# A change to a kernel

A Trainium2 kernel in raw Bass. Each change is traced through the code before it is run; then its result is given, and at the end why.

## The inputs

From the reference program:

~~~python
D_MODEL = 1024
BATCH = 1
SEQ = 2048
DEPTH = 2
RET_HEADS = 4
RET_QK_DIM = 64
RET_V_DIM = 128
RET_CHUNK = 128
MLA_HEADS = 4
MLA_Q_RANK = 384
MLA_KV_RANK = 256
MLA_NOPE_DIM = 128
MLA_ROPE_DIM = 64
MLA_V_DIM = 128
ATTN_BLOCK = 128
ROPE_DIM = 64
ROPE_BASE = 10000.0
CONV_WIDTH = D_MODEL
CONV_KERNEL = 31
EPS = 1e-6
RET_WIDTH = RET_HEADS * RET_V_DIM
MLA_WIDTH = MLA_HEADS * MLA_V_DIM
MIX_WIDTH = RET_WIDTH + MLA_WIDTH
EV_SPLITS = (RET_HEADS * RET_QK_DIM, RET_HEADS * RET_QK_DIM, RET_WIDTH, RET_WIDTH,
             MLA_Q_RANK, MLA_KV_RANK, MLA_ROPE_DIM, MLA_WIDTH)
EV_IN_WIDTH = 2 * RET_HEADS * RET_QK_DIM + 2 * RET_WIDTH + MLA_Q_RANK + MLA_KV_RANK + MLA_ROPE_DIM + MLA_WIDTH
OD_IN_WIDTH = 3 * CONV_WIDTH
N_EVEN = (DEPTH + 1) // 2
N_ODD = DEPTH // 2
kernel_name = 'hybrid_retention_mla_conformer_encoder'
~~~

The reference program's inputs, by name, type and shape:

~~~text
x: float32 [1, 2048, 1024]
c: float32 [1, 1024]
positions: int32 [1, 2048]
ada_w: float32 [2, 1024, 3072]
ada_b: float32 [2, 3072]
pre_g: float32 [2, 1024]
post_g: float32 [2, 1024]
ev_w_in: float32 [1, 1024, 2752]
ev_dec_f: float32 [1, 4]
ev_dec_b: float32 [1, 4]
ev_q_norm_g: float32 [1, 384]
ev_w_uq: float32 [1, 384, 768]
ev_kv_norm_g: float32 [1, 256]
ev_w_ukv: float32 [1, 256, 1024]
ev_w_out: float32 [1, 1024, 1024]
od_w_in: float32 [1, 1024, 3072]
od_b_in: float32 [1, 3072]
od_dw_w: float32 [1, 31, 1024]
od_dw_b: float32 [1, 1024]
od_ln_g: float32 [1, 1024]
od_ln_b: float32 [1, 1024]
od_w_out: float32 [1, 1024, 1024]
~~~

## The kernel

This version passes the check below. Parts that the changes do not touch are left out, as marked.

~~~python
import math
from contextlib import ExitStack
import concourse.bass as bass
from concourse import mybir
F32 = mybir.dt.float32
F32R = mybir.dt.float32r
I32 = mybir.dt.int32
ALU = mybir.AluOpType
ACT = mybir.ActivationFunctionType
AX = mybir.AxisListType
P = 128
D = 1024
S = 2048
# ... lines 14 to 16 left out
H = 4
DK, DV = 64, 128
QR, KVR = 384, 256
NOPE, ROPE = 128, 64
HALF = ROPE // 2
TAPS = 31
PAD = TAPS // 2
RET_COLS = 2 * H * DK + 2 * H * DV
MLA_COLS = QR + KVR + ROPE + H * DV
SCALE = float(NOPE + ROPE) ** -0.5
# ... lines 27 to 32 stand in the diff
K_KVG = K_QG + QR // P
K_END = K_KVG + KVR // P
R_GATE, R_POST, R_DEC = 0, 2 * D, 4 * D
R_END = R_DEC + 2 * H
RP_QF, RP_Q, RP_K, RP_V, RP_G, RP_ST = 0, 512, 768, 1024, 1536, 2048
RP_END = 2560
# ... lines 39 to 56 left out
def hold(eng, st, sem, value):
    eng.wait_ge(sem, value)
    if not isinstance(value, int):
        eng.sem_inc(st.held, 1)
def counters(nc, ctx):
# ... lines 62 to 65 left out
    def sem(name):
        taken.append(nc.alloc_semaphore(name=name))
        return taken[-1]
    ctx.callback(end)
    return sem
def open_store(nc, ctx, early):
    st = Store()
    def sb(name, shape, dt=F32):
        return ctx.enter_context(nc.sbuf_tensor(name, shape, dt))
    def sb_early(name, shape, dt=F32):
        return early.enter_context(nc.sbuf_tensor(name, shape, dt))
    st.const = sb("const", [P, C_FWD])
    st.cols = sb("cols", [P, K_END])
    st.silu_c = sb("silu_c", [P, KD])
# ... lines 80 to 86 stand in the diff
    st.neg_half = sb("neg_half", [P, 8])
    st.tail = sb("tail", [P, 8])
    st.lg = sb("lg", [P, 2 * H])
    st.early_at = nc.sbuf_base
    st.cos = sb_early("cos", [P, NT, HALF])
    st.sin = sb_early("sin", [P, NT, HALF])
    st.table = sb_early("table", [P, C_END - C_FWD])
    st.decay = sb_early("decay", [P, H, P])
# ... lines 95 to 97 left out
    st.h_t = dram("h_t", [NT, P, D])
    st.ret_pack = dram("ret_pack", [NT, P, RP_END])
    st.mix = dram("mix", [S, D])
    st.q_t = dram("q_t", [H, P, S])
    st.k_t = dram("k_t", [H, P, S])
    st.qr_t = dram("qr_t", [H, ROPE, S])
    st.v = dram("v", [S, H * DV])
    st.mla_gate = dram("mla_gate", [S, H * DV])
    st.x1 = dram("x1", [S, D])
    st.conv = dram("conv", [KD, P, S])
    st.odd_gate = dram("odd_gate", [KD, P, S])
    return st
def setup_room(nc, turning, spare, xn):
    su = Store()
    with ExitStack() as ctx:
        def sb(name, shape, dt=F32):
            return ctx.enter_context(nc.sbuf_tensor(name, shape, dt))
        su.late = 6
        su.on_pe = 2
        su.dec_row = sb("dec_row", [1, 2 * H])
        su.pos_i = sb("pos_i", [P, NT], I32)
        su.pos = sb("pos", [P, NT])
        su.ang, su.turns_i, su.turns, su.red, su.bit0, su.bit1 = turning
        su.low = sb("low", [P, 2 * H])
# ... lines 122 to 146 stand in the diff
    c_ready = sem("c_ready")
    mod_sum = sem("mod_sum")
    mod_turned = sem("mod_turned")
# ... lines 150 to 154 left out
    red_step = sem("red_step")
    clipped = sem("clipped")
    half_set = sem("half_set")
    dec_done = sem("dec_done")
    v_step = sem("v_step")
    e_ready = sem("e_ready")
    a_step = sem("a_step")
    ident = st.const[:, C_ID:C_ID + P]
    ones = st.const[:, C_ONE:C_ONE + P]
    w_view = w.rearrange("(k a p) n -> k p a n", p=P, a=2)
    ada_view = ada_w.rearrange("(k p) n -> k p n", p=P)
    def slot(k):
        return k if k < late else k - late + on_pe
    def sync(sp):
        def load_w(j, k, arrived):
            sp.dma_start(w_raw[:, 2 * k:2 * k + 2, j * BANK:(j + 1) * BANK],
                         w_view[k][:, :, j * BANK:(j + 1) * BANK]).then_inc(arrived, 16)
        sp.dma_start(st.cols[:], cols).then_inc(small_in, 16)
        sp.dma_start(st.const[:], const[:, 0:C_FWD]).then_inc(small_in, 16)
        sp.dma_start(xt[:, 0, :], x_pieces[0]).then_inc(x_ahead[0], 16)
        for k in range(late):
            sp.dma_start(ada[:, k, :], ada_view[k][:, 0:2 * D]).then_inc(ada_in[k], 16)
        for k in range(late, KD):
            sp.wait_ge(mod_sum, k - late + 1)
            for a in range(2):
                half = slice(a * D, (a + 1) * D)
# ... lines 181 to 183 left out
        sp.dma_start(xt[:, 1, :], x_pieces[1]).then_inc(x_ahead[1], 16)
        for j in range(1, 3):
            for k in range(KD // 2):
                load_w(j, k, w_in[j - 1][k])
    def scalar(act):
# ... lines 189 to 194 stand in the diff
        act.activation(tiny[:, 1, :], tiny[:, 0, :], ACT.Exp, scale=-1.0).then_inc(a_step, 1)
        act.wait_ge(x_ahead[0], 16)
        act.activation(xn[:], xt[:, 0, :], ACT.Square, accum_out=ssq[:, 0:1]).then_inc(ss_ready, 1)
        act.wait_ge(turn_ready, 1)
        act.activation(bit0[:], turns[:], ACT.Copy, scale=-6.28125).then_inc(bit_ready, 1)
        act.activation(bit1[:], turns[:], ACT.Copy, scale=-0.0019350051879882812).then_inc(bit_ready, 1)
# ... lines 201 to 207 stand in the diff
        act.activation(bit0[:], turns[:], ACT.Copy, scale=-3.0199159819e-07).then_inc(bit_ready, 1)
        act.wait_ge(red_step, 5)
        act.activation(st.sin[:].rearrange("p t f -> p (t f)"), red[:, 0, :], ACT.Sin)
        act.activation(st.cos[:].rearrange("p t f -> p (t f)"), red[:, 1, :], ACT.Sin).then_inc(turned_angles, 1)
    def gpsimd(pool):
        pool.memset(st.neg_half[:], -0.5).then_inc(half_set, 1)
        pool.wait_ge(pos_ready, 1)
        freq = st.table[:, C_FREQ - C_FWD:C_FREQ - C_FWD + HALF]
        pool.tensor_tensor(ang[:], su.pos[:].unsqueeze(2).broadcast_to([P, NT, HALF]),
                           freq.unsqueeze(1).broadcast_to([P, NT, HALF]), ALU.mult).then_inc(ang_ready, 1)
# ... lines 218 to 224 left out
        for i, bit in enumerate((bit1, bit0)):
# ... lines 226 to 233 left out
    def tensor(pe):
# ... lines 235 to 238 left out
        for k in range(on_pe):
# ... lines 240 to 243 left out
            if k == 0:
                pe.wait_ge(xn_ready, 1)
                for i in range(KD):
                    turned = pe.transpose(ps_h[i // 4][:, (i % 4) * P:(i % 4 + 1) * P], xn[:, i * P:(i + 1) * P], ident)
                turned.then_inc(h_turned, 1)
        mm.then_inc(mod_first, 1)
        for a in range(2):
            pe.wait_ge(mod_sum, KD - 1 + a)
            for m in range(a * KD, (a + 1) * KD):
                mm = pe.transpose(acc_ps[:, m * P:(m + 1) * P], acc[:, m * P:(m + 1) * P], ident)
                if m % 4 == 3:
                    mm.then_inc(mod_turned, 1)
    def vector(dve):
        n = [0]
        def step(ins):
            n[0] += 1
            ins.then_inc(v_step, 1)
# ... lines 261 to 273 left out
        dve.wait_ge(a_step, 1)
# ... lines 275 to 280 left out
        for c in (15, 13, 11, 9, 7, 5, 3):
            step(dve.scalar_tensor_tensor(u, u, 2.0 / c, s2, ALU.add, ALU.mult))
        step(dve.scalar_tensor_tensor(u, u, 2.0, s, ALU.add, ALU.mult))
# ... lines 284 to 290 stand in the diff
        for k in range(on_pe, late):
            dve.wait_ge(ada_in[k], 16)
            if k == on_pe:
                ins = dve.tensor_scalar(acc_ps[:], ada[:, k, :], st.silu_c[:, k:k + 1], None, ALU.mult)
            else:
                dve.wait_ge(mod_sum, k - on_pe)
                ins = dve.scalar_tensor_tensor(acc_ps[:], ada[:, k, :], st.silu_c[:, k:k + 1], acc_ps[:], ALU.mult, ALU.add)
            ins.then_inc(mod_sum, 1)
        for k in range(late, KD):
            for a in range(2):
                half = slice(a * D, (a + 1) * D)
# ... lines 302 to 312 left out
        def gains(at):
            c = slice(KD + at, KD + at + 4)
            step(dve.tensor_tensor(scale1[:, at:at + 4], mods[:, c], st.cols[:, b0 + KD + at:b0 + KD + at + 4], ALU.add))
            dve.scalar_tensor_tensor(st.gain[:, 0, at:at + 4], scale1[:, at:at + 4], 1.0, st.cols[:, K_PRE + at:K_PRE + at + 4],
# ... lines 317 to 321 left out
        dve.tensor_tensor(st.shift[:, 0, :], mods[:, 0:KD], st.cols[:, b0:b0 + KD], ALU.add)
# ... lines 323 to 326 left out
    def fold(dve):
        dve.wait_ge(a_step, 2)
        dve.tensor_scalar(st.k_w[:], st.k_w[:], float(DK) ** -0.5, None, ALU.mult)
    su.sync, su.scalar, su.gpsimd, su.tensor, su.vector, su.fold = sync, scalar, gpsimd, tensor, vector, fold
def project_retention(nc, st, su, sums, const, cols, row, positions, w, x_pieces, x, xt, xn, ps_h, w_hi, w_lo, w_raw, h_hi, h_lo,
                      pack, ahead, ada_w):
    with ExitStack() as ctx:
        def sb(name, shape, dt=F32):
            return ctx.enter_context(nc.sbuf_tensor(name, shape, dt))
        sem = counters(nc, ctx)
        ssq, ms, rstd = sums
# ... lines 338 to 345 stand in the diff
        def bank(name):
            return ctx.enter_context(nc.psum_tensor(name, [P, BANK], F32))
        ps_h0, ps_h1 = ps_h
        ps_qk, ps_v, ps_g, ps_qf, ps_t, ps_kv = [
            bank(n) for n in ("ps_qk", "ps_v", "ps_g", "ps_qf", "ps_t", "ps_kv")]
# ... lines 351 to 354 left out
        ss_ready = sem("ss_ready")
# ... lines 356 to 362 left out
        h_stored = [sem(f"h_stored{i}") for i in range(2)]
        qk_done = sem("qk_done")
        v_done = sem("v_done")
# ... lines 366 to 372 stand in the diff
        t_done = sem("t_done")
        kv_done = sem("kv_done")
        t_out = sem("t_out")
# ... lines 376 to 388 left out
        x_ahead = [sem(f"x_ahead{i}") for i in range(2)]
# ... lines 390 to 393 left out
        ident = st.const[:, C_ID:C_ID + P]
        x_tiles = x.rearrange("(n p) d -> n p d", p=P)
        gate_blocks = ada_w[:, 2 * D:3 * D].rearrange("(k p) (a n) -> k a p n", p=P, a=2)
        def rstds(pool, t, s):
            hold(pool, st, ss_ready, t + 1)
# ... lines 399 to 405 stand in the diff
        def _(sp):
            def load(t, s):
                hold(sp, st, xn_ready, t - 1)
                sp.dma_start(xt[:, s, :], x_tiles[NT - 1 - t]).then_inc(x_in[s], 16)
            def store(t, s):
                if isinstance(t, int) and t == 0:
                    sp.wait_ge(ht_first, 1)
                hold(sp, st, ht_ready, t + 1)
                sp.dma_start(st.h_t[NT - 1 - t], ht[:, s].rearrange("p k t -> p (k t)")).then_inc(h_stored[s], 16)
# ... lines 415 to 420 stand in the diff
                if not (isinstance(t, int) and t == 0):
                    hold(sp, st, gate_sum, t)
                sp.dma_start(gate_w[:], gate_blocks[pair][s]).then_inc(gate_w_in, 16)
# ... lines 424 to 443 left out
        def _(act):
            def norm(t, s, pair):
                if not (isinstance(t, int) and t < 2):
                    act.wait_ge(x_in[s], 16 * pair)
                act.activation(xn[:], xt[:, s, :], ACT.Square, accum_out=ssq[:, s:s + 1]).then_inc(ss_ready, 1)
                act.wait_ge(rstd_ready, t + 1)
                act.wait_ge(h_turned, t)
                act.activation(xn[:], xt[:, s, :], ACT.Copy, scale=rstd[:, s:s + 1]).then_inc(xn_ready, 1)
            def turn_out(t, s, pair):
# ... lines 453 to 455 left out
                for k in range(KD):
                    src = (ps_h0, ps_h1)[k // 4]
                    ins = act.activation(ht[:, s, k, :], src[:, (k % 4) * P:(k % 4 + 1) * P], ACT.Identity,
                                         scale=st.gain[:, 0, k:k + 1], bias=st.shift[:, 0, k:k + 1])
                ins.then_inc(ht_ready, 1)
# ... lines 461 to 464 left out
            def v_outs(t, s, pair):
                act.wait_ge(v_done, t + 1)
                act.wait_ge(pack_stored[s], 16 * pair)
                act.activation(pack[s][:, RP_V:RP_V + BANK], ps_v[:], ACT.Copy).then_inc(v_out, 1)
            def outs(t, s, pair):
# ... lines 470 to 477 stand in the diff
                act.activation(w_hi[:, *at], w_raw[:, *at], ACT.Copy).then_inc(hi_by_piece, 1)
            def split_w(j, k):
                at = slice(2 * k, 2 * k + 2), slice(j * BANK, (j + 1) * BANK)
                act.wait_ge(w_in[j - 1][k], 16)
                act.activation(w_hi[:, *at], w_raw[:, *at], ACT.Copy).then_inc(whi_done, 1)
# ... lines 483 to 486 left out
            for k in range(KD // 2):
                ins = act.activation(ht[:, 0, k, :], ps_h0[:, k * P:(k + 1) * P], ACT.Identity,
                                     scale=st.gain[:, 0, k:k + 1], bias=st.shift[:, 0, k:k + 1])
            ins.then_inc(ht_first, 1)
# ... lines 491 to 496 left out
            act.wait_ge(x_ahead[1], 16)
            act.wait_ge(h_turned, 1)
            act.activation(xn[:], xt[:, 1, :], ACT.Square, accum_out=ssq[:, 1:2]).then_inc(ss_ready, 1)
            split_w(1, 0)
            act.wait_ge(rstd_ready, 2)
            act.activation(xn[:], xt[:, 1, :], ACT.Copy, scale=rstd[:, 1:2]).then_inc(xn_ready, 1)
# ... lines 503 to 505 left out
                split_w(2, k)
            def step(t, s, pair):
                turn_out(t + 1, 1 - s, pair + s)
# ... lines 509 to 514 stand in the diff
            act.activation(st.decay[:], st.decay[:], ACT.Exp).then_inc(decay_exp, 1)
            with act.Fori(1, NT // 2 - 1) as j:
                for s in range(2):
                    step(2 * j + s, s, j)
# ... lines 519 to 521 left out
            v_outs(NT - 1, 1, NT // 2 - 1)
            outs(NT - 1, 1, NT // 2 - 1)
        @block.gpsimd
        def _(pool):
# ... lines 526 to 538 stand in the diff
                pool.wait_ge(hi_by_piece, k + 1)
                pool.tensor_tensor(w_lo[:, *at], w_raw[:, *at], w_hi[:, *at].bitcast(F32),
                                   ALU.subtract).then_inc(lo_by_pool, 1)
# ... lines 542 to 556 left out
        def _(dve):
            def split_lo(t, s):
                hold(dve, st, hi_ready, t + 1)
                dve.tensor_tensor(h_lo[s][:], ht[:, s], h_hi[s][:].bitcast(F32), ALU.subtract).then_inc(lo_ready, 1)
            def rope(t, tile):
                hold(dve, st, qk_done, t + 1)
                hold(dve, st, rope_done, t)
                z = ps_qk[:].rearrange("p (h a f) -> p (h a) f", h=2 * H, a=2)
                cos = st.cos[:, tile, :].unsqueeze(1).broadcast_to([P, 4 * H, HALF])
                sin = st.sin[:, tile, :].unsqueeze(1).broadcast_to([P, 4 * H, HALF])
                dve.tensor_tensor(rc[:].rearrange("p h a f -> p (h a) f"), z, cos, ALU.mult)
# ... lines 568 to 573 stand in the diff
                dve.tensor_copy(pack[s][0:DK, RP_ST:RP_END], ps_kv[0:DK, :]).then_inc(st_out, 1)
                hold(dve, st, st_out, 2 * t + 1)
                for h in range(H):
                    c = slice(h * DV, (h + 1) * DV)
                    ins = dve.scalar_tensor_tensor(back[DK:P, c], back[DK:P, c], st.c_w[DK:P, 1, h:h + 1],
                                                   ps_kv[DK:P, c], ALU.mult, ALU.add)
                ins.then_inc(back_done, 1)
            def split_w(j, k):
                at = slice(2 * k, 2 * k + 2), slice(j * BANK, (j + 1) * BANK)
# ... lines 583 to 586 left out
                dve.tensor_tensor(w_lo[:, *at], w_raw[:, *at], w_hi[:, *at].bitcast(F32),
                                  ALU.subtract).then_inc(lo_by_dve[j], 1)
            su.vector(dve)
            dve.wait_ge(gain_ready, 2)
            for k in range(KD // 2, KD):
                ins = dve.tensor_scalar(ht[:, 0, k, :], ps_h1[:, (k - KD // 2) * P:(k - KD // 2 + 1) * P],
                                        st.gain[:, 0, k:k + 1], st.shift[:, 0, k:k + 1], ALU.mult, ALU.add)
            ins.then_inc(ht_ready, 1)
            dve.wait_ge(hi_first, 1)
            dve.tensor_tensor(h_lo[0][:, 0:KD // 2, :], ht[:, 0, 0:KD // 2], h_hi[0][:, 0:KD // 2, :].bitcast(F32),
                              ALU.subtract).then_inc(lo_first, 1)
            dve.wait_ge(ht_ready, 1)
            dve.wait_ge(hi_ready, 1)
            dve.tensor_tensor(h_lo[0][:, KD // 2:KD, :], ht[:, 0, KD // 2:KD], h_hi[0][:, KD // 2:KD, :].bitcast(F32),
                              ALU.subtract).then_inc(lo_ready, 1)
# ... lines 602 to 609 left out
            def add_gate(t, s, pair):
                hold(dve, st, gate_w_in, 16 * t + 16)
                part = st.gate[0][:, s * BANK:(s + 1) * BANK]
                if isinstance(t, int) and t < 2:
                    ins = dve.tensor_scalar(part, gate_w[:], st.silu_c[:, 0:1], None, ALU.mult)
                else:
                    hold(dve, st, gate_sum, t - 1)
                    ins = dve.scalar_tensor_tensor(part, gate_w[:], st.silu_c[:, bass.ds(pair, 1)], part, ALU.mult, ALU.add)
                ins.then_inc(gate_sum, 1)
# ... lines 619 to 630 left out
            for h in range(H):
                dve.tensor_scalar(st.decay[:, h, :], st.table[:, 0:P], st.lg[:, h:h + 1], None, ALU.mult).then_inc(decay_sums, 1)
# ... lines 633 to 647 left out
        def _(pe):
            def turn(t):
# ... lines 650 to 653 left out
                for k in range(KD):
                    dst = (ps_h0, ps_h1)[k // 4]
                    mm = pe.transpose(dst[:, (k % 4) * P:(k % 4 + 1) * P], xn[:, k * P:(k + 1) * P], ident)
# ... lines 657 to 671 left out
            def tile(t, s, more):
# ... lines 673 to 679 left out
                if more:
                    turn(t + 1)
                pe.wait_ge(v_out, t)
# ... lines 683 to 696 stand in the diff
                pe.wait_ge(back_done, t)
                kwv = kw[:].rearrange("p h a f -> p h (a f)")
                for h in range(H):
                    mm = pe.matmul(ps_kv[:, h * DV:(h + 1) * DV], kwv[:, h, :],
                                   pack[s][:, RP_V + h * DV:RP_V + (h + 1) * DV], start=True, stop=True)
# ... lines 702 to 710 left out
def project_mla(nc, st, w_in, w_uq, w_ukv, first_raw, h_hi, h_lo, h_lo_at, pack, places, kr_keep, early, k_in, q_in, begun):
    with ExitStack() as ctx:
        def sb(name, shape, dt=F32):
            return ctx.enter_context(nc.sbuf_tensor(name, shape, dt))
        sem = counters(nc, ctx)
# ... lines 716 to 732 left out
        ssq, ms, rstd = [small.take(f"{n}2", [P, 2]) for n in ("ssq", "ms", "rstd")]
# ... lines 734 to 736 left out
        ct_hi, ct_lo = [nc.alloc_sbuf_tensor_at(n, [P, NR, GT], F32R, offset=ct_at + 4 * NR * GT * i) for i, n in enumerate(("ct_hi", "ct_lo"))]
        cn = sb("cn", [P, QR + KVR])
        kr = sb("kr", [P, 2, HALF])
        rc = sb("rc2", [P, H + 1, 2, HALF])
        rs = sb("rs2", [P, H + 1, 2, HALF])
# ... lines 742 to 749 left out
        def bank(name):
            return ctx.enter_context(nc.psum_tensor(name, [P, BANK], F32))
# ... lines 752 to 770 left out
        ss_ready = sem("ss_ready2")
# ... lines 772 to 799 left out
        ident = st.const[:, C_ID:C_ID + P]
# ... lines 801 to 821 left out
        def _(sp):
# ... lines 823 to 825 left out
            def load_pack(t, s):
# ... lines 827 to 829 left out
                sp.dma_start(pack[s][:], st.ret_pack[t]).then_inc(pack_in[s], 16)
# ... lines 831 to 833 left out
            def store_heads(g):
                at = slice(g * GT, (g + 1) * GT)
                for h in range(H):
                    for of_q, out, rows in ((0, kt_out, st.k_t), (1, qt_out, st.q_t)):
# ... lines 838 to 844 left out
                        sp.dma_start(rows[h][:, at], heads_t[i % 3][:]).then_inc(heads_stored[i % 3], 16)
# ... lines 846 to 881 left out
        def _(act):
# ... lines 883 to 910 left out
            def tile(t, s, pair):
                act.wait_ge(cq_done, t + 1)
                act.activation(cn[:, 0:QR], ps_cq[:, 0:QR], ACT.Square, accum_out=ssq[:, 0:1]).then_inc(ss_ready, 1)
                act.wait_ge(ckv_done, t + 1)
                act.wait_ge(ss_ready, 2 * t + 1)
                act.activation(cn[:, QR:], ps_ckv[:, 0:KVR], ACT.Square, accum_out=ssq[:, 1:2]).then_inc(ss_ready, 1)
# ... lines 917 to 921 left out
                act.activation(cn[:, QR:], ps_ckv[:, 0:KVR], ACT.Copy, scale=rstd[:, 1:2]).then_inc(cn_ready, 1)
# ... lines 923 to 947 left out
            def split_up():
                act.wait_ge(ukv_in, 16)
                for k in range(KVR // P):
                    act.activation(ukv_hi[:, k, :], ukv_raw[:, k, :], ACT.Copy,
                                   scale=st.cols[:, K_KVG + k:K_KVG + k + 1]).then_inc(up_hi, 1)
                act.wait_ge(uq_in, 16)
                for k in range(QR // P):
                    act.activation(uq_hi[:, k, :], uq_raw[:, k, :], ACT.Copy,
                                   scale=st.cols[:, K_QG + k:K_QG + k + 1]).then_inc(up_hi, 1)
# ... lines 957 to 965 left out
        def _(pool):
            def tile(t, s, pair):
                hold(pool, st, ss_ready, 2 * t + 2)
                pool.tensor_scalar(ms[:, 0:1], ssq[:, 0:1], 1.0 / QR, EPS, ALU.mult, ALU.add)
                pool.tensor_scalar(ms[:, 1:2], ssq[:, 1:2], 1.0 / KVR, EPS, ALU.mult, ALU.add).then_inc(ms_ready, 1)
# ... lines 971 to 995 left out
        def _(dve):
# ... lines 997 to 999 left out
            def tile(t, s, pair):
# ... lines 1001 to 1009 left out
                for h in range(H):
                    c = slice(h * DV, (h + 1) * DV)
                    ins = dve.scalar_tensor_tensor(fwd[0:DK, c], fwd[0:DK, c], st.c_w[0:DK, 0, h:h + 1],
# ... lines 1013 to 1015 left out
                for a, ps in enumerate((ps_s, ps_o)):
                    ins = dve.tensor_tensor(sd[:].rearrange("p (b a i) -> p a b i", a=2, i=P)[:, a],
# ... lines 1018 to 1028 left out
                for h in range(H):
                    ins = dve.bn_stats(stats[:, h, :], ps_o[:, h * DV:(h + 1) * DV])
                ins.then_inc(stats_done, 1)
                hold(dve, st, stats_done, t + 1)
                for h in range(H):
                    ins = dve.bn_aggr(mv[:, h, :], stats[:, h, :])
# ... lines 1035 to 1042 left out
                for h in range(H):
                    ins = dve.tensor_scalar(mixr[s][:, h * DV:(h + 1) * DV], ps_o[:, h * DV:(h + 1) * DV],
# ... lines 1045 to 1208 left out
    for a, (tensor, rows) in enumerate(((begun.kr_same, 0), (begun.kr_swap, 1))):
# ... lines 1210 to 1233 left out
def first_scores(nc, ctx, base, early_at):
    KB = 1024
# ... lines 1236 to 1238 left out
    def sem(name):
        return ctx.enter_context(nc.semaphore(name))
# ... lines 1241 to 1245 left out
        sem(n) for n in ("khi_done", "klo_done", "kr_hi", "kr_ready", "rot_hi", "rot_ready", "qhi_done", "qlo_first")]
# ... lines 1247 to 1250 left out
def attention(nc, st, ada_w, acc, kr_keep, early_at, early, k_in, q_in, begun, w_out, w_raw, w_lo, mix, mix_in, xt, x, x_in, out_stored):
    with ExitStack() as ctx:
        def sb(name, shape, dt=F32):
            return ctx.enter_context(nc.sbuf_tensor(name, shape, dt))
        sem = counters(nc, ctx)
# ... lines 1256 to 1284 left out
        ada = sb("ada2", [P, 3 * D // 2])
# ... lines 1286 to 1291 left out
        def bank(name):
            return ctx.enter_context(nc.psum_tensor(name, [P, BANK], F32))
# ... lines 1294 to 1322 left out
        ident = st.const[:, C_ID:C_ID + P]
# ... lines 1324 to 1423 left out
        def _(act):
# ... lines 1425 to 1427 left out
            def exps(n, s, b, kb):
# ... lines 1429 to 1433 left out
                act.activation(probs[s][b][:, kb * BANK:(kb + 1) * BANK], bank_of(n, b, kb), ACT.Exp, bias=bias[b % 2][:],
                               scale=SCALE, accum_out=sums[s][:, b, kb:kb + 1]).then_inc(exp_done, 1)
# ... lines 1436 to 1660 left out
def even_out(nc, st, x, acc, h_all, w_hi, w_lo, low, high, ps_a, ps_b, xn, xt1, wp, wp_src, mix, mix_in, xt0, x_in, out_stored):
    with ExitStack() as ctx:
        def sb(name, shape, dt=F32):
            return ctx.enter_context(nc.sbuf_tensor(name, shape, dt))
        sem = counters(nc, ctx)
        xt = [xt0, xt1]
# ... lines 1667 to 1704 left out
        ident = st.const[:, C_ID:C_ID + P]
# ... lines 1706 to 1750 left out
        def _(act):
# ... lines 1752 to 1762 left out
            def turned_out(t):
                act.wait_ge(x_turned, t + 1)
                for k in range(KD):
                    ins = act.activation(h_all[:, k, bass.ds(t * P, P)], ps_x[:, k * P:(k + 1) * P], ACT.Identity,
                                         scale=st.gain[:, 1, k:k + 1], bias=st.shift[:, 1, k:k + 1])
# ... lines 1768 to 1788 left out
        def _(pool):
            def rstd(ss, ms, r, n, before, mid, done):
# ... lines 1791 to 1906 left out
def odd_in(nc, st, w_in, h_all, h_lo, h_hi, w_next, w_raw, w_hi, w_lo, tail, low, high, ps_a, ps_b, wp, o, later):
    with ExitStack() as ctx:
        def sb(name, shape, dt=F32):
            return ctx.enter_context(nc.sbuf_tensor(name, shape, dt))
        sem = counters(nc, later)
# ... lines 1912 to 1929 left out
        for c, before in ((2, whole(G, 0)[0:3]), (3, whole(G, 0)[3:4]), (4, whole(G, 1)), (5, whole(G, 2)[0:3]),
                          (6, whole(G, 2)[3:4]), (7, whole(G, 3))):
# ... lines 1932 to 2067 left out
        def _(pool):
# ... lines 2069 to 2085 left out
            def rstd(ss, ms, r, squared, done):
# ... lines 2087 to 2109 left out
        def _(act):
# ... lines 2111 to 2148 left out
            def turned_out(t):
                for k in range(KD):
                    ins = act.activation(h_all[:, k, t * P:(t + 1) * P], ps_x15[:, k * P:(k + 1) * P], ACT.Identity,
                                         scale=st.gain[:, 1, k:k + 1], bias=st.shift[:, 1, k:k + 1])
# ... lines 2153 to 2172 left out
            for s, (i, tb) in enumerate(SLOTS):
# ... lines 2174 to 2188 left out
                if s == TURN_N - 1:
                    act.wait_ge(o.n_turned, 1)
                    for k in range(KD):
                        ins = act.activation(o.act_t[:, k, :], o.ps_v[:, k * P:(k + 1) * P], ACT.Silu,
                                             scale=st.cols[:, K_LNG + k:K_LNG + k + 1], bias=st.cols[:, K_LNB + k:K_LNB + k + 1])
                    ins.then_inc(o.act_done, 1)
        @block.vector
        def _(dve):
# ... lines 2197 to 2234 left out
            def stats(t):
                dve.wait_ge(o.v_turned, t + 1)
                for n in range(2):
                    ins = dve.bn_stats(o.stats[:, n, :], o.ps_v[:, n * BANK:(n + 1) * BANK])
# ... lines 2239 to 2284 left out
        def _(pe):
            ident = st.const[:, C_ID:C_ID + P]
# ... lines 2287 to 2324 left out
def odd_tiles(nc, ctx, st, room, soon, ps_b, out):
# ... lines 2326 to 2328 left out
    def sem(name):
        return ctx.enter_context(nc.semaphore(name))
# ... lines 2331 to 2337 left out
    o.xt = [at("x_o0", soon.conv_o1, (P, D)), room.take("x_o1", [P, D])]
# ... lines 2339 to 2368 left out
def odd_out(nc, st, w_hi, w_lo, o, ps_a):
    with ExitStack() as ctx:
        sem = counters(nc, ctx)
        vt, gt, xt, nt, act_t, m_t, m_hi, m_lo, yn, res = o.vt, o.gt, o.xt, o.nt, o.act_t, o.m_t, o.m_hi, o.m_lo, o.yn, o.res
# ... lines 2373 to 2392 left out
        ident = st.const[:, C_ID:C_ID + P]
# ... lines 2394 to 2404 left out
        def _(sp):
# ... lines 2406 to 2413 left out
            def load_x(t, s):
                sp.dma_start(xt[s][:], x1_tiles[t]).then_inc(x_in[s], 16)
# ... lines 2416 to 2436 left out
        def _(act):
            def activate(t):
# ... lines 2439 to 2442 left out
                for k in range(KD):
                    ins = act.activation(act_t[:, k, :], ps_n[:, k * P:(k + 1) * P], ACT.Silu,
                                         scale=st.cols[:, K_LNG + k:K_LNG + k + 1], bias=st.cols[:, K_LNB + k:K_LNB + k + 1])
                ins.then_inc(act_done, 1)
# ... lines 2447 to 2469 left out
        def _(pool):
# ... lines 2471 to 2480 left out
            def tile(t, s, pair, ahead):
# ... lines 2482 to 2486 left out
                if last:
# ... lines 2488 to 2497 left out
                    pool.tensor_tensor(res[s][:, halves[0]], yn[:, halves[0]], xt[s][:, halves[0]], ALU.add).then_inc(last_res[0], 1)
# ... lines 2499 to 2506 left out
                pool.tensor_tensor(res[s][:], yn[:], xt[s][:], ALU.add).then_inc(res_done, 1)
            over_tiles(pool, tile)
        @block.vector
        def _(dve):
            def norm(t):
                hold(dve, st, v_turned, t + 1)
                for n in range(2):
                    ins = dve.bn_stats(stats[:, n, :], ps_v[:, n * BANK:(n + 1) * BANK])
                ins.then_inc(stats_done, 1)
# ... lines 2516 to 2519 left out
                dve.tensor_scalar(nt[:], ps_v, mv[:, 0:1], rv[:, 1:2], ALU.subtract, ALU.mult).then_inc(n_done, 1)
            def split(t, s):
                hold(dve, st, mhi_done, t + 1)
                dve.tensor_tensor(m_lo[s][:], m_t[:], m_hi[s][:].bitcast(F32), ALU.subtract).then_inc(mlo_done, 1)
            def tile(t, s, pair, ahead):
# ... lines 2525 to 2530 left out
                if isinstance(t, int) and t == NT - 1:
# ... lines 2532 to 2537 left out
                    dve.tensor_tensor(res[s][:, halves[1]], yn[:, halves[1]], xt[s][:, halves[1]], ALU.add).then_inc(last_res[1], 1)
# ... lines 2539 to 2542 left out
        def _(pe):
            def turn_v(t, s, pair):
                pe.wait_ge(v_in[s], 16 * pair + 16)
                pe.wait_ge(n_done, t)
                for k in range(KD):
                    mm = pe.transpose(ps_v[:, k * P:(k + 1) * P], vt[s][:, k, :], ident)
                mm.then_inc(v_turned, 1)
            def turn_n(t):
                pe.wait_ge(n_done, t + 1)
                pe.wait_ge(act_done, t)
                for k in range(KD):
                    mm = pe.transpose(ps_n[:, k * P:(k + 1) * P], nt[:, k * P:(k + 1) * P], ident)
                mm.then_inc(n_turned, 1)
            def tile(t, s, pair, ahead):
# ... lines 2557 to 2567 left out
                for n in range(2):
                    c = slice(n * BANK, (n + 1) * BANK)
# ... lines 2570 to 2582 left out
def host_arrays(inputs):
    import numpy as np
    a = {k: np.asarray(v) for k, v in inputs.items()}
    f = np.float32
# ... lines 2587 to 2598 stand in the diff
        on_partitions(a["c"][0]), on_partitions(a["ada_b"].reshape(-1)), on_partitions(a["pre_g"].reshape(-1)),
        on_partitions(a["od_ln_g"][0]), on_partitions(a["od_ln_b"][0]),
        odd.transpose(2, 1, 0).reshape(P, KD * O_END),
        on_partitions(a["ev_q_norm_g"][0]), on_partitions(a["ev_kv_norm_g"][0])], axis=1)
    row = np.concatenate([a["ada_b"][0, 2 * D:], a["ada_b"][1, 2 * D:], a["post_g"].reshape(-1),
                          a["ev_dec_f"][0], a["ev_dec_b"][0]])[None, :]
    out = {"consts": const, "columns": np.ascontiguousarray(cols), "rows": np.ascontiguousarray(row),
           "positions": np.ascontiguousarray(a["positions"].reshape(NT, P).T),
           "x": a["x"][0], "ada_w": a["ada_w"]}
    for n in ("ev_w_in", "ev_w_uq", "ev_w_ukv", "ev_w_out", "od_w_in", "od_w_out"):
        out[n] = a[n][0]
    return {k: np.ascontiguousarray(v) for k, v in out.items()}
def hybrid_trunk(nc, consts, columns, rows, positions, x, ada_w, ev_w_in, ev_w_uq, ev_w_ukv, ev_w_out,
                 od_w_in, od_w_out, out):
    with ExitStack() as ctx:
        early = ExitStack()
        st = open_store(nc, ctx, early)
        st.rows = rows
        shared, weights, raws = ExitStack(), ExitStack(), ExitStack()
        shared.enter_context(nc.sbuf_tensor("to_line", [P, (lined_up(nc.sbuf_base) - nc.sbuf_base) // 4], F32))
# ... lines 2619 to 2621 left out
        for i in range(2):
            h_lo_at.append((nc.sbuf_base + 31) // 32 * 32)
            h_lo.append(shared.enter_context(nc.sbuf_tensor(f"h_lo{i}", [P, KD, P], F32R)))
        pack = []
        for i in range(2):
            early_at = nc.sbuf_base
            pack.append(shared.enter_context(nc.sbuf_tensor(f"pack{i}", [P, RP_END], F32)))
        w_hi = weights.enter_context(nc.sbuf_tensor("w1_hi", [P, KD, RET_COLS], F32R))
        w1_at = (nc.sbuf_base + 31) // 32 * 32
        w_lo = weights.enter_context(nc.sbuf_tensor("w1_lo", [P, KD, RET_COLS], F32R))
        w_raw = nc.alloc_sbuf_tensor_at("w1_raw", [P, KD, RET_COLS], F32, offset=w1_at)
        xt = weights.enter_context(nc.sbuf_tensor("xt", [P, 2, D], F32))
        xn = weights.enter_context(nc.sbuf_tensor("xn", [P, D], F32))
        ps_h = [weights.enter_context(nc.psum_tensor(f"ps_h{i}", [P, BANK], F32)) for i in range(2)]
        x_pieces = [x[(NT - 1 - i) * P:(NT - i) * P, :] for i in range(2)]
        half = NT * HALF
# ... lines 2638 to 2642 left out
        sums = [weights.enter_context(nc.sbuf_tensor(n, [P, 2], F32)) for n in ("ssq", "ms", "rstd")]
        su = setup_room(nc, turning, spare, xn)
# ... lines 2645 to 2664 left out
        KB = 1024
        ctx.enter_context(nc.sbuf_tensor("to_line2", [P, (lined_up(nc.sbuf_base) - nc.sbuf_base) // 4], F32))
        base = nc.sbuf_base
        with ExitStack() as modulation:
            acc = modulation.enter_context(nc.sbuf_tensor("mod_acc", [P, 3 * D], F32, side="right"))
            acc_at, end = nc.sbuf_top, nc.sbuf_top + 12 * KB
            w_raw, w_lo = [nc.alloc_sbuf_tensor_at(n, [P, KD, D], dt, offset=base) for n, dt in (("wo_raw", F32), ("wo_lo", F32R))]
# ... lines 2672 to 2686 left out
        xn = nc.alloc_sbuf_tensor_at("xn_e", [P, D], F32, offset=acc_at - 4 * KB)
# ... lines 2688 to 2695 left out
        w_raw = nc.alloc_sbuf_tensor_at("w_last", w_place, F32, offset=h_at)[:, :, 0, :]
# ... lines 2697 to 2726 left out
~~~

## The check

Each version is built for the chip and then run in the instruction-level simulator with its race detector on. The run must end, and the outputs must be finite and agree with the reference within bounds. A version can fail by a data race, a semaphore race, a deadlock, NaN or inf, wrong values, a read of memory that it has not written, or a refusal by the build. The simulator fills memory that was never written with NaN and refuses most reads of bytes that still belong to an earlier tile.

## Change 1, to the kernel above

~~~diff
--- before.py
+++ after.py
@@ -27,6 +27,8 @@
 BANK = 512
 C_ID, C_ONE, C_FWD, C_BWD, C_IDX, C_FREQ = 0, P, 2 * P, 3 * P, 4 * P, 4 * P + 4
 C_END = C_FREQ + HALF
+C_STEP = C_END
+C_ALL = C_STEP + P
 K_C, K_ADAB, K_PRE, K_LNG, K_LNB = 0, KD, 7 * KD, 9 * KD, 10 * KD
 K_ODD, O_DWB, O_BIN, O_END = 11 * KD, TAPS, TAPS + 1, TAPS + 4
 K_QG = K_ODD + KD * O_END
@@ -80,7 +82,7 @@
     st.gain = sb("gain", [P, 2, KD])
     st.shift = sb("shift", [P, 2, KD])
     st.gate = [sb("gate0", [P, D])]
-    st.q_w = sb("q_w", [P, H, 2])
+    st.q_w = sb("q_w", [P, H])
     st.k_w = sb("k_w", [P, H, 2])
     st.c_w = sb("c_w", [P, 2, H])
     st.held = ctx.enter_context(nc.semaphore("held"))
@@ -122,25 +124,25 @@
         su.logit = sb("logit", [P, 2 * H])
         su.tiny = sb("tiny", [P, 8, 2 * H])
         su.expw = sb("expw", [P, 2 * H])
-        su.expq = sb("expq", [P, H, 2])
         su.expk = sb("expk", [P, H, 2])
         su.ada = sb("ada", [P, su.late, 2 * D])
         su.acc = spare
         su.mods = sb("mods", [P, 2 * KD])
         su.scale1 = sb("scale1", [P, KD])
         su.mods_pe = sb("mods_pe", [P, 2 * KD])
+        su.step_t = sb("step_t", [P, P])
         su.dec_ps = ctx.enter_context(nc.psum_tensor("dec_ps", [P, BANK], F32))
         su.mod_ps = ctx.enter_context(nc.psum_tensor("mod_ps", [P, BANK], F32))
         su.acc_ps = ctx.enter_context(nc.psum_tensor("acc_ps", [P, 2 * D], F32))
     return su
-def setup(st, su, sem, const, cols, row, positions, ada_w, w, w_raw, xt, x_pieces, xn, ps_h, ssq, rstd, x_ahead, ss_ready,
+def setup(st, su, step_in, sem, const, cols, row, positions, ada_w, w, w_raw, xt, x_pieces, xn, ps_h, ssq, rstd, x_ahead, ss_ready,
           rstd_ready, rstds, xn_ready, h_turned, w0_in, w_in, gain_ready, turned_angles):
     late, on_pe = su.late, su.on_pe
     ada, acc, acc_ps, mod_ps, dec_ps = su.ada, su.acc, su.acc_ps, su.mod_ps, su.dec_ps
     ang, turns_i, turns, red, bit0, bit1 = su.ang, su.turns_i, su.turns, su.red, su.bit0, su.bit1
     tiny, low, logit, lg = su.tiny, su.low, su.logit, st.lg
     mods, mods_pe, scale1 = su.mods, su.mods_pe, su.scale1
-    expw, expq, expk = su.expw, su.expq, su.expk
+    expw, expk = su.expw, su.expk
     small_in = sem("small_in")
     ada_in = [sem(f"ada_in{i}") for i in range(late)]
     half_in = [sem(f"half_in{i}") for i in range(4)]
@@ -189,6 +191,7 @@
         act.dma_start(st.table[:], const[:, C_FWD:C_END]).then_inc(small_in, 16)
         act.dma_start(su.dec_row[:], row[:, R_DEC:R_END]).then_inc(small_in, 16)
         act.dma_start(su.pos_i[:], positions).then_inc(small_in, 16)
+        act.dma_start(su.step_t[:], const[:, C_STEP:C_ALL]).then_inc(step_in, 16)
         act.wait_ge(small_in, 80)
         act.activation(st.silu_c[:], st.cols[:, K_C:K_C + KD], ACT.Silu).then_inc(c_ready, 1)
         act.wait_ge(v_step, 3)
@@ -201,7 +204,6 @@
         act.wait_ge(rstd_ready, 1)
         act.activation(xn[:], xt[:, 0, :], ACT.Copy, scale=rstd[:, 0:1]).then_inc(xn_ready, 1)
         act.wait_ge(e_ready, 1)
-        act.activation(st.q_w[:], expq[:], ACT.Exp)
         act.activation(st.k_w[:], expk[:], ACT.Exp)
         act.activation(st.c_w[:].rearrange("p d h -> p (d h)"), expw[:], ACT.Exp).then_inc(a_step, 1)
         act.wait_ge(red_step, 2)
@@ -284,7 +286,8 @@
         step(dve.tensor_tensor(lg[:], low[:], u, ALU.subtract))
         idx = st.table[:, C_IDX - C_FWD:C_IDX - C_FWD + 4]
         lgv = lg[:].rearrange("p (d h) -> p h d", d=2)
-        dve.tensor_tensor(expq[:], lgv, idx[:, 0:2].unsqueeze(1).broadcast_to([P, H, 2]), ALU.mult)
+        for d in range(2):
+            dve.tensor_copy(st.q_w[d * DK:(d + 1) * DK, :], lg[d * DK:(d + 1) * DK, d * H:(d + 1) * H])
         dve.tensor_tensor(expk[:], lgv, idx[:, 2:4].unsqueeze(1).broadcast_to([P, H, 2]), ALU.mult)
         dve.tensor_scalar(expw[:], lg[:], float(P), None, ALU.mult).then_inc(e_ready, 1)
         dve.wait_ge(c_ready, 1)
@@ -338,8 +341,9 @@
         ht = sb("ht", [P, 2, KD, P])
         rc = sb("rc", [P, 2 * H, 2, HALF])
         rs = sb("rs", [P, 2 * H, 2, HALF])
-        qk = sb("qk", [P, 2 * H, 2, HALF])
-        qf = sb("qf", [P, H, 2, DK])
+        qq = sb("qq", [P, H, 2, 2, HALF])
+        kk = sb("kk", [P, H, 2, HALF])
+        q_decay = sb("q_decay", [P, H, P])
         kw = sb("kw", [P, H, 2, DK])
         gate_w = sb("gate_w", [P, BANK])
         back = sb("back", [P, H * DV])
@@ -366,7 +370,9 @@
         g_done = sem("g_done")
         rope_mul = sem("rope_mul")
         rope_done = sem("rope_done")
-        qf_done = sem("qf_done")
+        qf_out = sem("qf_out")
+        step_in = sem("step_in")
+        q_decay_done = sem("q_decay_done")
         kw_done = sem("kw_done")
         v_out = sem("v_out")
         g_out = sem("g_out")
@@ -399,7 +405,7 @@
             pool.tensor_scalar(ms[:, s:s + 1], ssq[:, s:s + 1], 1.0 / D, EPS, ALU.mult, ALU.add).then_inc(ms_ready, 1)
             hold(pool, st, ms_ready, t + 1)
             pool.tensor_tensor(rstd[:, s:s + 1], ms[:, s:s + 1], st.neg_half[:, 0:1], ALU.pow).then_inc(rstd_ready, 1)
-        setup(st, su, sem, const, cols, row, positions, ada_w, w, w_raw, xt, x_pieces, xn, ps_h, ssq, rstd, x_ahead, ss_ready,
+        setup(st, su, step_in, sem, const, cols, row, positions, ada_w, w, w_raw, xt, x_pieces, xn, ps_h, ssq, rstd, x_ahead, ss_ready,
               rstd_ready, rstds, xn_ready, h_turned, w0_in, w_in, gain_ready, turned_angles)
         block = ctx.enter_context(nc.Block())
         @block.sync
@@ -415,6 +421,7 @@
                 hold(sp, st, v_out, t + 1)
                 hold(sp, st, g_out, t + 1)
                 hold(sp, st, t_out, 2 * t + 2)
+                hold(sp, st, qf_out, t + 1)
                 hold(sp, st, st_out, 2 * t + 2)
                 sp.dma_start(st.ret_pack[NT - 1 - t], pack[s][:]).then_inc(pack_stored[s], 16)
             def load_gate(t, s, pair):
@@ -470,8 +477,13 @@
                 act.wait_ge(g_done, t + 1)
                 act.activation(pack[s][:, RP_G:RP_G + BANK], ps_g[:], ACT.Silu).then_inc(g_out, 1)
                 act.wait_ge(t_done, t + 1)
-                act.activation(pack[s][:, RP_QF:RP_QF + BANK], ps_qf[:], ACT.Copy).then_inc(t_out, 1)
-                act.activation(pack[s][:, RP_Q:RP_Q + BANK], ps_t[:], ACT.Copy).then_inc(t_out, 1)
+                act.activation(pack[s][:, RP_K:RP_V], ps_t[:, 0:RP_V - RP_K], ACT.Copy).then_inc(t_out, 1)
+                act.wait_ge(qf_out, t + 1)
+                for r in range(2):
+                    rows = slice(r * DK, (r + 1) * DK)
+                    ins = act.activation(pack[s][rows, RP_Q:RP_K].rearrange("p (b t) -> p b t", t=P),
+                                         ps_qf[:].rearrange("p (b r t) -> p b r t", r=2, t=P)[rows, :, r, :], ACT.Copy)
+                ins.then_inc(t_out, 1)
             def first_hi(k):
                 at = slice(2 * k, 2 * k + 2), slice(0, BANK)
                 act.wait_ge(w0_in[k], 16)
@@ -509,6 +521,10 @@
                 v_outs(t, s, pair)
                 norm(t + 2, s, pair + 1)
                 outs(t, s, pair)
+            act.wait_ge(step_in, 16)
+            for h in range(H):
+                ins = act.activation(q_decay[:, h, :], su.step_t[:], ACT.Exp, scale=st.q_w[:, h:h + 1])
+            ins.then_inc(q_decay_done, 1)
             step(0, 0, 0)
             step(1, 1, 0)
             act.wait_ge(decay_sums, 2 * H)
@@ -526,13 +542,15 @@
             def rotate(t):
                 hold(pool, st, rope_mul, t + 1)
                 hold(pool, st, t_done, t)
-                pool.tensor_tensor(qk[:, :, 0], rc[:, :, 0], rs[:, :, 1], ALU.subtract)
-                pool.tensor_tensor(qk[:, :, 1], rc[:, :, 1], rs[:, :, 0], ALU.add).then_inc(rope_done, 1)
+                for a, op in enumerate((ALU.subtract, ALU.add)):
+                    c, s = rc[:, :, a], rs[:, :, 1 - a]
+                    pool.tensor_tensor(qq[:, :, :, a], c[:, 0:H].unsqueeze(2).broadcast_to([P, H, 2, HALF]),
+                                       s[:, 0:H].unsqueeze(2).broadcast_to([P, H, 2, HALF]), op)
+                    ins = pool.tensor_tensor(kk[:, :, a], c[:, H:2 * H], s[:, H:2 * H], op)
+                ins.then_inc(rope_done, 1)
                 hold(pool, st, rope_done, t + 1)
-                pool.tensor_tensor(qf[:], qk[:, 0:H].rearrange("p h a f -> p h (a f)").unsqueeze(2).broadcast_to([P, H, 2, DK]),
-                                   st.q_w[:].unsqueeze(3).broadcast_to([P, H, 2, DK]), ALU.mult).then_inc(qf_done, 1)
                 hold(pool, st, kv_done, t)
-                pool.tensor_tensor(kw[:], qk[:, H:2 * H].rearrange("p h a f -> p h (a f)").unsqueeze(2).broadcast_to([P, H, 2, DK]),
+                pool.tensor_tensor(kw[:], kk[:].rearrange("p h a f -> p h (a f)").unsqueeze(2).broadcast_to([P, H, 2, DK]),
                                    st.k_w[:].unsqueeze(3).broadcast_to([P, H, 2, DK]), ALU.mult).then_inc(kw_done, 1)
             def split_w(j, k):
                 at = slice(2 * k, 2 * k + 2), slice(j * BANK, (j + 1) * BANK)
@@ -568,6 +586,10 @@
                 dve.tensor_tensor(rs[:].rearrange("p h a f -> p (h a) f"), z, sin, ALU.mult).then_inc(rope_mul, 1)
             def states(t, s, pair):
                 hold(dve, st, pack_stored[s], 16 * pair)
+                hold(dve, st, t_done, t + 1)
+                if isinstance(t, int) and t == 0:
+                    dve.wait_ge(q_decay_done, 1)
+                dve.tensor_tensor(pack[s][:, RP_QF:RP_Q], ps_qf[:], q_decay[:].rearrange("p h t -> p (h t)"), ALU.mult).then_inc(qf_out, 1)
                 hold(dve, st, back_done, t)
                 dve.tensor_copy(pack[s][DK:P, RP_ST:RP_END], back[DK:P, :]).then_inc(st_out, 1)
                 hold(dve, st, kv_done, t + 1)
@@ -683,14 +705,15 @@
                 project(ps_v, s, BANK, v_done, 1 if begins else None)
                 pe.wait_ge(g_out, t)
                 project(ps_g, s, 2 * BANK, g_done, 2 if begins else None)
-                pe.wait_ge(qf_done, t + 1)
+                pe.wait_ge(rope_done, t + 1)
                 pe.wait_ge(t_out, 2 * t)
-                qfv = qf[:].rearrange("p h a f -> p h (a f)")
-                qkv = qk[:].rearrange("p (b h) a f -> p b (h a f)", h=2)
+                pe.wait_ge(qf_out, t)
+                twice = qq[:].rearrange("p h d a f -> p h (d a f)")
+                pairs = kk[:].rearrange("p (b h) a f -> p b (h a f)", h=2)
                 for h in range(H):
-                    pe.transpose(ps_qf[:, h * P:(h + 1) * P], qfv[:, h, :], ident)
-                for b in range(H):
-                    mm = pe.transpose(ps_t[:, b * P:(b + 1) * P], qkv[:, b, :], ident)
+                    pe.transpose(ps_qf[:, h * P:(h + 1) * P], twice[:, h, :], ident)
+                for b in range(H // 2):
+                    mm = pe.transpose(ps_t[:, b * P:(b + 1) * P], pairs[:, b, :], ident)
                 mm.then_inc(t_done, 1)
                 pe.wait_ge(kw_done, t + 1)
                 pe.wait_ge(v_out, t + 1)
@@ -2587,12 +2610,14 @@
     def on_partitions(v):
         return v.reshape(-1, P).T
     i = np.arange(P)
-    const = np.zeros((P, C_END), f)
+    const = np.zeros((P, C_ALL), f)
     const[:, C_ID:C_ID + P] = np.eye(P)
     const[:, C_ONE:C_ONE + P] = 1
     const[:, C_FWD:C_FWD + P] = np.maximum(i[None, :] - i[:, None], 0)
     const[:, C_BWD:C_BWD + P] = np.maximum(i[:, None] - i[None, :], 0)
     const[:, C_IDX:C_IDX + 4] = np.stack([i + 1, P - i, P - 1 - i, i], 1)
+    const[0:DK, C_STEP:C_ALL] = i + 1
+    const[DK:P, C_STEP:C_ALL] = P - i
     const[:, C_FREQ:C_END] = 10000.0 ** (-np.arange(0, ROPE, 2) / ROPE)
     odd = np.concatenate([a["od_dw_w"][0], a["od_dw_b"], a["od_b_in"].reshape(3, D)]).reshape(O_END, KD, P)
     cols = np.concatenate([
~~~

### Trace

1. The diff, in order.
- Constants: `C_STEP` = 548, `C_ALL` = 676.
- `st.q_w` goes from [P,H,2] to [P,H].
- Setup room: `expq` goes (32 B), `step_t` comes (512 B). `setup` takes `step_in`.
- ACT setup queue: a new DMA into `su.step_t`; the Exp into `q_w` goes.
- DVE setup: two copies `lg` -> `q_w`, by partition half.
- Retention room: `qk`, `qf` (2 KiB each) become `qq` (2), `kk` (1), `q_decay` (2). `qf_done` becomes `qf_out`, `step_in`, `q_decay_done`.
- SP store waits also on `qf_out`. ACT `outs` is rewritten. ACT fills `q_decay`. Pool `rotate` is rewritten. DVE `states` gains a product. PE transposes `qq` and `kk`. The host adds step columns.

2. Constants and load. The host fills columns 548..675 with i+1 on partitions 0..63 and P-i on 64..127; `C_FREQ:C_END` is still filled separately. `act.wait_ge(small_in, 80)` needs five loads: `cols`, `const`, `table`, `dec_row`, `pos_i`. The sixth uses its own `step_in`, and `act.wait_ge(step_in, 16)` precedes the reads of `su.step_t`. One DMA, one full count of 16.

3. `q_w`. Is it written before its reader? DVE copies lg[0:64, 0:4] and lg[64:128, 4:8], then issues `expk` and `expw`; the last increments `e_ready`. VectorE is a strict FIFO, and the removed `expq` write was published the same way. ACT has `act.wait_ge(e_ready, 1)` in setup, long before using `scale=st.q_w[:, h:h+1]`. The read of `lg` follows `step(dve.tensor_tensor(lg[:], ...))`, exactly where `expq` read it. The rest of `step` is left out, but `expk` still reads `lg` there. Each copy starts input and output in the same quadrant.

4. Values. q_decay[p,h,t] = exp(step[p,t]·q_w[p,h]): lower half exp((t+1)·lg_f), upper exp((P-t)·lg_b). Formerly q was scaled per token by exp(lg·idx), with idx i+1 and P-i, then transposed to rows (d f). Now q is duplicated over d, transposed, then multiplied with the same factor at (d, t). Same result.

5. Space in bytes. Store: 1024 + 1504 + 32 + 64 + 64 + 4096 + six of 32 = 6976; early: 2048 + 2048 + 1184 + 2048 = 7328; together 14304, or 14336 if `to_line` pads modestly (its rule is left out). If the left-out lines hold two `h_hi` of 4096: 8192; `h_lo` 8192, `pack` 20480, `w_hi` and `w_lo` 98304, `xt` 8192, `xn` 4096, sums 96. Running total 161888. Setup now: small ones 544, `ada` 49152, `mods`/`scale1`/`mods_pe` 160, `step_t` 512 = 50368. Sum 212256 against about 208 KiB. It fits by about 736 B on this count. The tensors of `turning` could not already be separate there, since the old total was 211776. Retention's room (23 KiB) is below setup's peak.

6. Aliasing. `setup_room` closes its stack, so the retention tensors lie over it. Offsets if both start at one base: `ht` 0–8 KiB, `rc` 8–10, `rs` 10–12, `qq` 12–14, `kk` 14–15, `q_decay` 15–17, `kw` 17–19, `gate_w` 19–21, `back` 21–23. `ada` slot 1 covers about 8.5–16.5, slot 2 16.5–24.5; `step_t` is near 49.7. Does ACT overwrite live `ada` bytes with `q_decay`? Slot 1 is read by PE for the sums; slot 2 by DVE for k=2 and again k=6. All those precede `gains`, whose result ACT uses in `scale=st.gain[:, 0, k:k + 1]` for tile 0, earlier in the same queue. The wait there is in a left-out line, but the read of `gain` and the existing write of `ht` over slot 0 need the same order. `step_t` overlaps none of the 23 KiB. The moved `kw`, `gate_w` and `back` stay over slot 2, as before. The place of the `ahead` prefetch is left out.

7. Pool `rotate`. c[:,0:H] is [P,4,32], broadcast to [P,4,2,32]; `qq[:, :, :, a]` has that shape. a=0: rc0-rs1; a=1: rc1+rs0; `kk` alike on heads 4..7. That reproduces the old rotation. `rope_done` is raised by the last of four instructions; each core works in order and the Trainium skill states completion needs all eight cores, so it covers the others. `hold(pool, st, t_done, t)` protects `qq` and `kk` from PE's previous reads. `kw` reads `kk` after `hold(..., rope_done, t + 1)` and after `kv_done`.

8. PE. `rope_done` t+1 replaces `qf_done`; both sources are published by it. ps_qf has readers DVE (`qf_out`) and ACT (`t_out`). At t=0 both thresholds are 0; at t=1 they are `t_out` 2 and `qf_out` 1; at t=15, 30 and 15. Both readers of tile t-1 are finished then. `t_out` still rises twice a tile: once on K, once on the last Q copy.

9. ACT `outs` layout. K: ps_t[:, 0:256] to 768..1023, blocks of heads (0,1) and (2,3), as the old third and fourth blocks. Q: block b, row half r takes head 2b+r from ps_qf rows r·64.., where the duplicate holds that q. This matches the old pairing. The unwritten half of ps_t is never read.

10. Bank conflict between DVE and ACT on ps_qf? ACT reads it only after `act.wait_ge(qf_out, t + 1)`, raised by DVE's product. The K copy meanwhile is on ps_t, another bank. The product has one PSUM input, which VectorE allows.

11. `pack`. DVE's QF write follows `hold(dve, st, pack_stored[s], 16 * pair)`; ACT's writes follow that wait in `v_outs`. SP's store now has `hold(sp, st, qf_out, t + 1)` besides `t_out`. Closed on both writing engines and on the store.

12. Deadlock? New edge: ACT outs(t) waits on the head of DVE states(t), which needs t_done(t+1). At t=0: ACT fills `q_decay`, turn_out(1), v_outs(0), norm(2), then outs(0); PE's t_done needs rope_done 1 beyond projections and turn(1), and DVE's product needs that and `q_decay_done`. At t=1 PE needs qf_out 1 and t_out 2, both reached. In states the product precedes the kv_done wait, so no circle with PE's `v_out` and `kw_done`. A circle would need DVE to require turn_out(t+2) before states(t); DVE's tile order is left out, and one split ahead only needs turn_out(t+1), which step(t) issues before outs(t). The decay wait comes after step(1), and the printed lines give no dependence of `decay_sums` on ACT past that.

13. Weighing. No certain fault emerges. The riskiest new access is ACT reading ps_qf after DVE in the same bank, closed by `act.wait_ge(qf_out, t + 1)`. Residual risk lies in the thin setup space, the left-out DVE order and the prefetch placement. The forecast is a pass.

Verdict before the run: it passes the check (chance of passing: 84 in 100).

### Result

The version passed the check. It also gave the right result on a Trainium2 chip.

## Why change 1 passed

A near version failed with a data race:

~~~text
RaceCondition: Single-core race (core 0)
WRITE(ada) without proper synchronization with prior op WRITE(step_t) that updates step_in to 16, but this WRITE only waited on step_in >= 0. Both are SDMA packets (numbered per (queue, engine) ring, over the whole run, in the order their producers registered them): prior is packets on HWDGE queue of Activation (qActDynamicHW) engines 0,1,2,3,4,5,6,7,8,9,10,11,12,13,14,15 (#3 on engine 0); current is packets on HWDGE queue of SP (qSPDynamicHW) engines 0,1,2,3,4,5,6,7,8,9,10,11,12,13,14,15 (#5 on engine 0): different DMA queues, and nothing but a waited semaphore orders packets across queues. R [cut]
[cut]
~~~

From that version to this one (the hunks that bear on the fault; 6 others are left out):

~~~diff
--- before.py
+++ after.py
@@ -131,9 +131,10 @@
         su.scale1 = sb("scale1", [P, KD])
         su.mods_pe = sb("mods_pe", [P, 2 * KD])
+        su.step_t = sb("step_t", [P, P])
         su.dec_ps = ctx.enter_context(nc.psum_tensor("dec_ps", [P, BANK], F32))
         su.mod_ps = ctx.enter_context(nc.psum_tensor("mod_ps", [P, BANK], F32))
         su.acc_ps = ctx.enter_context(nc.psum_tensor("acc_ps", [P, 2 * D], F32))
     return su
-def setup(st, su, step_t, q_decay, sem, const, cols, row, positions, ada_w, w, w_raw, xt, x_pieces, xn, ps_h, ssq, rstd, x_ahead, ss_ready,
+def setup(st, su, step_in, sem, const, cols, row, positions, ada_w, w, w_raw, xt, x_pieces, xn, ps_h, ssq, rstd, x_ahead, ss_ready,
           rstd_ready, rstds, xn_ready, h_turned, w0_in, w_in, gain_ready, turned_angles):
     late, on_pe = su.late, su.on_pe
@@ -192,5 +192,5 @@
         act.dma_start(su.dec_row[:], row[:, R_DEC:R_END]).then_inc(small_in, 16)
         act.dma_start(su.pos_i[:], positions).then_inc(small_in, 16)
-        act.dma_start(step_t[:], const[:, C_STEP:C_ALL]).then_inc(step_in, 16)
+        act.dma_start(su.step_t[:], const[:, C_STEP:C_ALL]).then_inc(step_in, 16)
         act.wait_ge(small_in, 80)
         act.activation(st.silu_c[:], st.cols[:, K_C:K_C + KD], ACT.Silu).then_inc(c_ready, 1)
@@ -206,9 +206,5 @@
         act.wait_ge(e_ready, 1)
         act.activation(st.k_w[:], expk[:], ACT.Exp)
-        act.activation(st.c_w[:].rearrange("p d h -> p (d h)"), expw[:], ACT.Exp)
-        act.wait_ge(step_in, 16)
-        for h in range(H):
-            ins = act.activation(q_decay[:, h, :], step_t[:], ACT.Exp, scale=st.q_w[:, h:h + 1])
-        ins.then_inc(a_step, 1)
+        act.activation(st.c_w[:].rearrange("p d h -> p (d h)"), expw[:], ACT.Exp).then_inc(a_step, 1)
         act.wait_ge(red_step, 2)
         act.activation(bit0[:], turns[:], ACT.Copy, scale=-3.0199159819e-07).then_inc(bit_ready, 1)
@@ -349,5 +345,4 @@
         kk = sb("kk", [P, H, 2, HALF])
         q_decay = sb("q_decay", [P, H, P])
-        step_t = sb("step_t", [P, P])
         kw = sb("kw", [P, H, 2, DK])
         gate_w = sb("gate_w", [P, BANK])
@@ -524,4 +522,8 @@
                 norm(t + 2, s, pair + 1)
                 outs(t, s, pair)
+            act.wait_ge(step_in, 16)
+            for h in range(H):
+                ins = act.activation(q_decay[:, h, :], su.step_t[:], ACT.Exp, scale=st.q_w[:, h:h + 1])
+            ins.then_inc(q_decay_done, 1)
             step(0, 0, 0)
             step(1, 1, 0)
~~~

The place most likely to break was memory shared by two rooms. `setup_room` closes its stack, so tensors of the retention room lie over `ada`. Here `su.step_t = sb("step_t", [P, P])` sits in the setup room, after `ada`, so its DMA shares no bytes with the `ada` loads.

In the near version `step_t` followed `q_decay` in the retention room. If both rooms start at one base, that is 17 to 17.5 KiB, inside `ada` slot 2 (about 16.5 to 24.5 KiB). The message names exactly this pair: `WRITE(ada)` from SP against `WRITE(step_t)` from Activation, with step_in waited only to 0. Counted from 0, #3 on Activation fits the `step_t` load and #5 on SP fits `ada[:, 2]`, likely.

The rule comes from the message, and the Trainium skill agrees: only a waited semaphore orders DMAs of different queues.

`q_decay` still lies over `ada` slots 1 and 2. Its fill moved out of `setup` to just before `step(0, 0, 0)`, after ACT has used `st.gain`, which depends on the modulation sums. Whether the earlier fill was a fault as well is not shown: the printed part of the report names only the `step_t` pair. The chip result was right too.

The trace in hindsight. The forecast was right. Step 6 decided it: it asked which retention tensors lie over `ada` and found `step_t` clear of them. One false number there: "`step_t` near 49.7". Recounted, 544 + 49152 + 160 = 49856 B, about 48.7 KiB; the conclusion stands, since the retention tensors end at 23 KiB. Its "stay over slot 2, as before" is loose too: on the same offsets the old `kw` lay at 16 to 18 KiB, and slot 1 then ended near 16.6 KiB, so `kw` used to straddle slots 1 and 2. Step 5 assumed two `h_hi` of 4096 B in left-out lines, step 6 the `gain` wait and the `ahead` place, step 12 the DVE tile order. The pass settles that the room fits, that no such cycle stops the run, and that no overlap was reported as a race. It does not confirm the 736 B figure.

To carry over. When a change adds a DMA that is issued during setup, check which room owns its destination: a tensor of a later room lies over the setup buffers, and loads of another queue into those bytes need a waited semaphore.
